# A change to a kernel

A Trainium2 kernel in Tile. Each change is traced through the code before it is run; then its result is given, and at the end why.

## The inputs

From the reference program:

~~~python
D_MODEL = 2048
BATCH = 1
SEQ = 256
DEPTH = 1
HEAD_DIM = 128
NSA_HEADS = 8
NSA_KV_HEADS = 2
CMP_LEN = 32
CMP_STRIDE = 16
CMP_HIDDEN = 2 * HEAD_DIM
SEL_BLOCK = 64
SEL_TOP_N = 16
NSA_WINDOW = 512
NSA_Q_CHUNK = 64
SWA_HEADS = 8
SWA_KV_HEADS = 2
SWA_WINDOW = 128
MOBA_HEADS = 8
MOBA_KV_HEADS = 2
MOBA_BLOCK = 256
MOBA_TOP_K = 3
MOBA_Q_CHUNK = 16
BAND_BLOCK = 128
N_BUCKETS = 32
BUCKET_MAX_DIST = 128
TOTAL_HEADS = NSA_HEADS + SWA_HEADS + MOBA_HEADS
N_BRANCHES = 3
MIX_WIDTH = NSA_HEADS * HEAD_DIM
D_FF = 4 * D_MODEL
RMS_EPS = 1e-6
NEG_INF = -1e30
FORCE_SCORE = 1e30
TINY = 1e-30
SPLIT_POINTS = tuple(int(v) for v in np.cumsum(SPLIT_SIZES)[:-1])
D_IN = sum(SPLIT_SIZES)
DEPTH_2 = 2
CHUNK = 64
Q_BLOCK = 128
NORM_EPS = 1e-6
A_HEADS = 8
A_HEAD_DIM = 128
IDX_HEADS = 16
IDX_DIM = 64
TOPK_MAX = 256
POOL_WINDOWS = (2, 4, 8, 16)
POOL_GROUP = 256
POOL_WIDTH = POOL_GROUP * len(POOL_WINDOWS)
C_HEADS = 8
Q_LORA = 512
KV_LORA = 256
QK_NOPE = 128
QK_ROPE = 64
def setup_inputs(seed=0):
    out = dict(first_inputs(seed))
    for name, value in second_inputs(seed + 1).items():
        if name != "x":
            out[name + "_2"] = value
    return out
def setup_inputs(seed=0):
    import zlib
    import numpy as np
    out = dict(_drawn_inputs(seed))
    spreads = {}
    factors = {'swa_sinks': 4.01,
     'norm_mix': 3.519,
     'q_norm_g_2': 8.0,
     'kv_norm_g_2': 4.335,
     'lru_ba_2': 200.0,
     'lru_bx_2': 153.408,
     'lru_conv_b_2': 64.0,
     'lru_wa_2': 35.768,
     'lru_lambda_2': 26.432,
     'lru_conv_w_2': 8.0,
     'lru_wx_2': 8.0}
    for name, (base, spread) in spreads.items():
        noise = np.random.default_rng([zlib.crc32(name.encode()), seed]).standard_normal(out[name].shape)
        drawn = base * np.exp(spread * noise) if base else spread * noise
        out[name] = jnp.asarray(drawn.astype(out[name].dtype))
    for name, factor in factors.items():
        out[name] = (out[name] * factor).astype(out[name].dtype)
    return out
~~~

## The kernel

This version passes the check below. Parts that the changes do not touch are left out, as marked.

~~~python
# ... lines 1 to 5 stand in the diff
import concourse.tile as tile
from concourse import mybir
from concourse.bass_utils import run_bass_kernel_spmd
F32 = mybir.dt.float32
F32R = mybir.dt.float32r
BF16 = mybir.dt.bfloat16
I32 = mybir.dt.int32
AF = mybir.ActivationFunctionType
ALU = mybir.AluOpType
AX = mybir.AxisListType
P = 128
T = 256
DM = 2048
KT = DM // P
# ... lines 20 to 28 stand in the diff
    groups = []
    fs = list(fs)
    ks = ks or list(range(k0, k0 + nk))
    if nk >= 16:
        while head and len(fs) >= 4:
            four, fs = fs[:4], fs[4:]
            flat = [(k, f) for k in ks for f in four]
            groups.append((four, [flat[i:i + 16] for i in range(0, len(flat), 16)]))
            head = False
        for f in fs:
            flat = [(k, f) for k in ks]
            groups.append(([f], [flat[i:i + 16] for i in range(0, len(flat), 16)]))
    else:
        per = 16 // nk
        for i in range(0, len(fs), per):
# ... lines 44 to 48 left out
            groups.append((some, [flat]))
    return groups
def pack_w(w, groups):
# ... lines 52 to 54 left out
    for _, chunks in groups:
        for ch in chunks:
            ks = np.array([k for k, _ in ch])
            fs = np.array([f for _, f in ch])
            outs.append(t[ks, :, fs, :].transpose(1, 0, 2).reshape(P, len(ch) * P))
# ... lines 60 to 113 left out
GA = chunk_specs(16, [8, 9, 10, 11, 12, 13, 16, 17] + list(range(0, 8)))
# ... lines 115 to 127 left out
GCD = chunk_specs(16, list(range(7, 15)) + list(range(7)) + list(range(15, 23)))
GQU = chunk_specs(4, range(12))
GKU = chunk_specs(2, range(8))
def host_arrays(i):
# ... lines 132 to 154 left out
    cw1 = np.asarray(i["cmp_w1"])[0].reshape(2, 4, 8, P, 256)
# ... lines 156 to 177 left out
    a["wCD"] = pack_w(cols, GCD)
# ... lines 179 to 188 left out
    v = {"norm_mix": i["norm_mix"][0], "norm_mlp": i["norm_mlp"][0], "norm_final": i["norm_final"],
# ... lines 190 to 204 left out
class Kern:
    def __init__(self, ctx, tc, I, out, dbg=None, stop=None):
        self.tc, self.nc, self.I, self.out = tc, tc.nc, I, out
        self.dbg_out = dbg or {}
        self.stop = stop
        tp = lambda name, **k: ctx.enter_context(tc.tile_pool(name=name, **k))
        self.cp = tp("cp", bufs=1)
        self.wp = tp("wp", bufs=2)
        self.ap = tp("ap", bufs=NACT)
        self.ep = tp("ep", bufs=2)
        self.sp = tp("sp", bufs=4)
        self.dp = tp("dp", bufs=1, space=bass.MemoryType.DRAM)
# ... lines 217 to 223 stand in the diff
    def act_tile(self, dt=F32, name="a"):
        return self.ap.tile([P, 512], dt, tag="act", name=name, bufs=NACT)
    def tmp(self, w=T, tag="u", bufs=4, dt=F32):
        return self.ep.tile([P, w], dt, tag=tag, name=tag, bufs=bufs)
    def small(self, w, tag, bufs=3):
        return self.sp.tile([P, w], F32, tag=tag, name=tag, bufs=bufs)
# ... lines 230 to 232 left out
        return self.pp.tile([P, 512], F32, tag="ps", name="ps_s", bufs=2)
# ... lines 234 to 236 left out
        return self.pp.tile([P, 512], F32, tag="po", name="ps_o", bufs=1)
    def vec(self, name, f):
        o, w = VEC[name]
        return self.vecs[:, o + f:o + f + 1]
# ... lines 241 to 260 stand in the diff
            self.nc.sync.dma_start(q[i], ap[:, i * 512:(i + 1) * 512])
        return q
    def raw_chunk(self, ap, w=2048):
# ... lines 264 to 284 stand in the diff
        fs, chunks = group
# ... lines 286 to 299 stand in the diff
                first, last = seen[f] == 0, seen[f] == tot[f] - 1
                mm = nc.tensor.matmul
                if f in direct:
                    mm(ps[f][:, 0:T], lhsT=h, rhs=x[:, 0:T], start=first, stop=False)
                    mm(ps[f][:, 0:T], lhsT=h, rhs=x[:, T:2 * T], start=False, stop=False)
                    mm(ps[f][:, 0:T], lhsT=l, rhs=x[:, 0:T], start=False, stop=last)
                elif first:
                    mm(ps[f], lhsT=h, rhs=x, start=True, stop=False)
                    mm(ps[f][:, T:2 * T], lhsT=l, rhs=x[:, 0:T], start=False, stop=last)
                else:
                    mm(ps[f][:, T:2 * T], lhsT=l, rhs=x[:, 0:T], start=False, stop=False)
                    mm(ps[f], lhsT=h, rhs=x, start=False, stop=last)
                seen[f] += 1
        out = []
        for f in fs:
            e = evac(f, ps[f])
            if e is not None and next(e, e) is not e:
                out.append(e)
# ... lines 318 to 321 left out
    def linear(self, groups, w, a, evac, k0=0, norm=None, rate=0.0, c=0, direct=()):
        rest = []
        for i, g in enumerate(groups):
            n = len(g[1])
            early = norm is not None and i < 2
            some = self.group(g, [w[c + j] for j in range(n)], a, evac, k0, norm.pre if early and i == 0 else None,
                              direct, early)
            c += n
            if early:
                rest += some
                if i == 0:
                    norm.stats()
                if i == min(1, len(groups) - 1):
                    norm.finish()
                    for e in rest:
# ... lines 337 to 342 stand in the diff
            self.credit -= 1.0
            while self.side:
                try:
                    next(self.side[0])
# ... lines 347 to 349 left out
    def drain_to(self, left):
        while len(self.side) > left:
            for _ in self.side.pop(0):
                pass
    def drain(self):
        while self.side:
            for _ in self.side[0]:
# ... lines 357 to 359 left out
    def sum_ps(self, ps, out=None):
        t0 = self.tmp(tag="t0", bufs=3)
        self.nc.scalar.copy(t0, ps[:, T:2 * T])
        u = self.tmp(tag="u", bufs=4) if out is None else out
        self.tt(u, ps[:, 0:T], t0, ADD)
        return u
    def linear_tok(self, w, nk, cols, ngrp, a, evac, rate=0.0):
# ... lines 367 to 370 left out
        for g in range(ngrp):
            ps = {(th, s): self.acc_ps() for th in range(2) for s in range(sub)}
            for c in range(nk // per):
                wh, wl = self.chunk(w[ci])
                ci += 1
                for kk in range(per):
                    k = c * per + kk
                    st, sp = k == 0, k == nk - 1
                    for th in range(2):
                        h = a[k][:, th * P:(th + 1) * P]
                        l = a[k][:, T + th * P:T + (th + 1) * P]
                        for s in range(sub):
                            o = kk * cols + s * 512
                            nc.tensor.matmul(ps[th, s], lhsT=h, rhs=wh[:, o:o + 512], start=st, stop=False)
                            nc.tensor.matmul(ps[th, s], lhsT=h, rhs=wl[:, o:o + 512], start=False, stop=False)
                            nc.tensor.matmul(ps[th, s], lhsT=l, rhs=wh[:, o:o + 512], start=False, stop=sp)
                if c < nk // per - 1:
                    self.step(rate)
            for (th, s), p in ps.items():
                evac(th, g * sub + s, p)
            self.step(rate)
    def narrow(self, w_ap, n, a, sel):
        nc = self.nc
        raw = self.raw_chunk(w_ap, KT * n)
        ps = self.s_ps()
        for i in range(2):
            wt = self.act_tile(F32R, "wnar")
            r3 = raw[:, i * 8 * n:(i + 1) * 8 * n].rearrange("p (k n) -> p k n", n=n)
            w3 = wt[:, :16 * n].rearrange("p (k n) -> p k n", n=2 * n)
            nc.scalar.copy(w3[:, :, 0:n], r3)
            self.tt(w3[:, :, n:2 * n], r3, w3[:, :, 0:n].bitcast(F32), SUB)
# ... lines 402 to 407 left out
        for th in range(2):
            for part in range(2):
                o = part * T + th * P
                nc.tensor.matmul(po[:, th * n:(th + 1) * n], lhsT=z[0:2 * n, o:o + P],
                                 rhs=self.cst[0:2 * n, sel:sel + n], start=(part == 0), stop=(part == 1))
        return po
    def stat(self, st, src, scale=None):
        sq = self.tmp(tag="sq", bufs=3)
        if scale is None:
            self.nc.scalar.activation(sq, src, AF.Square)
        else:
            self.nc.scalar.activation(sq, src, AF.Square, scale=scale)
        if st[1] is not None:
            if st[0] is None:
                st[0] = self.ep.tile([P, T], F32, tag="nacc", name="nacc", bufs=2)
                self.nc.gpsimd.tensor_copy(st[0], st[1])
            else:
                self.tt(st[0], st[0], st[1], ADD, self.nc.gpsimd)
        st[1] = sq
# ... lines 427 to 445 stand in the diff
        return r
    def over_partitions(self, r, warm=0):
# ... lines 448 to 454 stand in the diff
        if warm:
# ... lines 456 to 468 stand in the diff
            pass
# ... lines 470 to 493 stand in the diff
        return n
    def softmax(self, qk, row, add, sink=None, gate=None, guard=True):
        nc = self.nc
        ps = self.s_ps()
        n = len(qk)
        for i, (q, k) in enumerate(qk):
            nc.tensor.matmul(ps[:, 0:T], lhsT=q[:, P:T], rhs=k, start=(i == 0), stop=(i == n - 1))
        for i, (q, k) in enumerate(qk):
            nc.tensor.matmul(ps[:, T:T + P], lhsT=q[:, 0:P], rhs=k[:, 0:P], start=(i == 0), stop=(i == n - 1))
        lg = self.tmp(384, "lg", 2)
        mx, den = self.small(2, "mx"), self.small(2, "den")
        add1, add0 = add
        self.stt(lg[:, 0:T], ps[:, 0:T], row[:, 1:2], add1, MUL, ADD)
        self.stt(lg[:, T:T + P], ps[:, T:T + P], row[:, 0:1], add0, MUL, ADD)
        nc.vector.tensor_reduce(out=mx[:, 1:2], in_=lg[:, 0:T], axis=AX.X, op=MAX, negate=True)
        nc.vector.tensor_reduce(out=mx[:, 0:1], in_=lg[:, T:T + P], axis=AX.X, op=MAX, negate=True)
        if sink is not None:
            self.ts(mx, mx, sink[1], None, MIN)
# ... lines 512 to 514 left out
        if sink is not None:
            es = self.small(2, "es")
            nc.scalar.activation(es, mx, AF.Exp, bias=sink[0])
            self.tt(den, den, es, ADD)
        if guard:
            self.ts(den, den, TINY, None, MAX)
        rd = self.small(2, "rd")
        nc.vector.reciprocal(rd, den)
        if gate is not None:
            self.tt(rd, rd, gate, MUL)
        self.ts(p[:, 0:T], p[:, 0:T], rd[:, 1:2], None, MUL)
        self.ts(p[:, T:T + P], p[:, T:T + P], rd[:, 0:1], None, MUL)
        return p
    def after(self, ins):
        return self.tc.issue_after(ins.ins)
    def softmax_blocks(self, qk, row, bm, box):
        nc = self.nc
        ps = self.s_ps()
        for i, (q, k) in enumerate(qk):
            nc.tensor.matmul(ps[:, 0:T], lhsT=q[:, P:T], rhs=k, start=(i == 0), stop=False)
        nc.tensor.matmul(ps[:, P:T], lhsT=bm[:, 0:P], rhs=bm[:, P:T], start=False, stop=True)
        for i, (q, k) in enumerate(qk):
            nc.tensor.matmul(ps[:, T:T + P], lhsT=q[:, 0:P], rhs=k[:, 0:P], start=(i == 0), stop=False)
        nc.tensor.matmul(ps[:, T:T + P], lhsT=bm[:, 0:P], rhs=bm[:, P:T], start=False, stop=True)
        mx, den, rd = self.small(2, "mx"), self.small(2, "den"), self.small(2, "rd")
        p = self.tmp(384, "p", 2)
        for th, a, e in ((1, 0, T), (0, T, T + P)):
            nc.vector.tensor_reduce(out=mx[:, th:th + 1], in_=ps[:, a:e], axis=AX.X, op=MAX, negate=True)
        self.tt(mx, mx, row, MUL)
        for th, a, e in ((1, 0, T), (0, T, T + P)):
            with self.after(box["last"]):
                box["exp"] = nc.scalar.activation(p[:, a:e], ps[:, a:e], AF.Exp, bias=mx[:, th:th + 1],
                                                  scale=row[:, th:th + 1], accum_out=den[:, th:th + 1])
        nc.vector.reciprocal(rd, den)
        for th, a, e in ((1, 0, T), (0, T, T + P)):
            self.ts(p[:, a:e], p[:, a:e], rd[:, th:th + 1], None, MUL)
        return p
    def transposed(self, p):
        nc = self.nc
        pt = self.t_ps()
        for o, s in ((0, T), (P, 0), (2 * P, P)):
            nc.tensor.transpose(pt[:, o:o + P], p[:, s:s + P], self.ident)
        pts = self.tmp(384, "pts", 2)
        nc.scalar.copy(pts, pt[:, 0:384])
# ... lines 559 to 563 left out
    def heads(self, units):
        units = list(units)
        p, pts = {}, {}
        for i in range(len(units) + 2):
# ... lines 568 to 573 left out
            yield
    def out_split(self, po, dname=None):
        a = self.act_tile(F32R, "o")
        self.nc.scalar.copy(a[:, 0:T], po[:, 0:T])
        self.tt(a[:, T:2 * T], po[:, 0:T], a[:, 0:T].bitcast(F32), SUB)
        return a
    def load_x(self, pairs=range(8)):
        if pairs[0] == 0:
            self.x, self.x2 = [], []
        for i in pairs:
            t = self.act_tile(name="x")
            self.nc.sync.dma_start(t, self.I["xT"][i])
            self.x2.append(t)
            self.x += [t[:, 0:T], t[:, T:2 * T]]
    def setup(self):
        nc, I = self.nc, self.I
        self.ones = self.cp.tile([P, P], F32, tag="ones", name="ones")
        nc.gpsimd.memset(self.ones, 1.0)
# ... lines 592 to 600 stand in the diff
        nc, I = self.nc, self.I
        nc.sync.dma_start(self.cst, I["cst"])
        nc.sync.dma_start(self.vecs[:, 16:NVEC], I["vecs"][:, 16:NVEC])
    def bias_tables(self):
        nc, I = self.nc, self.I
# ... lines 606 to 620 left out
    def repeat_bias(self, h):
        with self.tc.issue_after(self.loaded.ins):
            self.nc.sync.dma_start(self.rep[h // 8][h % 8], self.gd[h:h + 1, :].to_broadcast([P, 512]))
    def toeplitz(self, h, t=None):
        if t is None:
# ... lines 626 to 632 left out
    def put(self, store, i, ps, rb=None, name="z"):
# ... lines 634 to 636 left out
        if rb is None:
            self.sum_ps(ps, d)
        else:
            u = self.sum_ps(ps)
            yield
            self.tt(d, u, rb.rb, MUL)
        return d
    def tok_evac(self, store, r, name):
        def ev(th, g, ps):
            store[th, g] = self.act_tile(name=name)
            self.nc.scalar.activation(store[th, g], ps, AF.Copy, scale=r[:, th:th + 1])
        return ev
    def compress(self, kc, vc):
        nc, I, half = self.nc, self.I, self.half
# ... lines 651 to 656 left out
        for kv, src in ((0, kc), (1, vc)):
            blk = [self.act_tile(F32R, "blk")[:, :480].rearrange("p (l m) -> p l m", l=8) for _ in range(4)]
            for n in range(2):
                s = src[:, n * T:(n + 1) * T]
                win = bass.AP(tensor=s.tensor, offset=s.offset, ap=[s.ap[0], [1, 32], [16, 15]])
                pe = cpos[:, kv * 32:(kv + 1) * 32].unsqueeze(2).to_broadcast([P, 32, 15])
                bt = self.act_tile(name="bt")
                b3 = bt[:, :480].rearrange("p (l c) -> p l c", l=32)
                self.tt(b3, win, pe, ADD)
                for i, b in enumerate(blk):
                    hi, src3 = b[:, :, n * 15:(n + 1) * 15], b3[:, i * 8:(i + 1) * 8, :]
                    nc.scalar.copy(hi, src3)
# ... lines 669 to 681 stand in the diff
                    low = (hp[0:30, 0:256], blk[c][:, l8, 0:30], wl[:, w])
                    for i, (o, lhs, rhs) in enumerate((big, low) if l == 0 else (low, big)):
                        nc.tensor.matmul(o, lhsT=lhs, rhs=rhs, start=(l == 0 and i == 0), stop=(l == 31 and i == 1))
                yield
            hs = self.act_tile(name="hsum")
            nc.vector.tensor_copy(hs[0:60, 0:256], hp[0:60, 0:256])
            h2 = self.s_ps()
            for jh in range(2):
                nc.tensor.matmul(h2[:, jh * 30:(jh + 1) * 30], lhsT=hs[0:60, jh * P:(jh + 1) * P],
                                 rhs=self.cst[0:60, C_S30:C_S30 + 30], start=True, stop=True)
            hid = self.cp.tile([P, 2, 30], F32, tag=f"hid{kv}", name=f"hid{kv}")
            nc.scalar.activation(hid.rearrange("p j m -> p (j m)"), h2[:, 0:60], AF.Gelu_apprx_tanh)
            ps = self.s_ps()
            if kv == 0:
# ... lines 696 to 712 left out
            yield
    def scores_cmp(self, qa, rs, gs, toe, box):
# ... lines 715 to 718 left out
        for th in range(2):
# ... lines 720 to 729 left out
            for i in range(4):
                bias = toe[i].rearrange("p (h s) -> p h s", h=2)[:, :, s0:T:16]
                self.stt(l3[:, 2 * i:2 * i + 2, 0:nk], p3[:, 2 * i:2 * i + 2, 0:nk], rs[:, th:th + 1], bias, MUL, ADD)
            mx = self.small(8, "mxc", 1)
            nc.vector.tensor_reduce(out=mx, in_=l3, axis=AX.X, op=MAX)
            self.tt(l3, l3, mx.unsqueeze(2).to_broadcast([P, 8, 15]), SUB)
# ... lines 736 to 741 left out
            den = self.small(8, "denc", 1)
            nc.vector.tensor_reduce(out=den, in_=e3, axis=AX.X, op=ADD)
            self.ts(den, den, TINY, None, MAX)
            rd = self.small(8, "rdc", 1)
# ... lines 746 to 748 left out
        yield
        pct = box["pct"] = self.act_tile(name="pct")
        pt = self.t_ps()
        for g in range(2):
            for th in range(2):
                nc.tensor.transpose(pt[:, g * T + th * P:g * T + (th + 1) * P],
                                    pc[:, th * T + g * P:th * T + (g + 1) * P], self.ident)
        nc.scalar.copy(pct, pt)
# ... lines 757 to 774 stand in the diff
        self.bias_tables()
        toe = {}
        def bias_a():
            for h in range(8):
                self.repeat_bias(h)
                if h % 2:
                    yield
# ... lines 782 to 785 left out
            yield
        self.side = [self.compress(kv[0], kv[1]), bias_a()]
        self.linear(GA[2:], I["wA"], hs, a_evac, c=c, rate=0.6)
        va = {}
        self.linear_tok(I["wAv"], KT, 512, 1, hs, self.tok_evac(va, r, "va"), rate=0.6)
        ga = self.narrow(I["wAg"], 24, hs, C_S24)
        gs = self.cp.tile([P, 2, 24], F32, tag="gs", name="gs")
        for th in range(2):
            nc.scalar.activation(gs[:, th, :], ga[:, th * 24:(th + 1) * 24], AF.Sigmoid, scale=r[:, th:th + 1])
        oa, ob, oc = [], [], []
        box = {}
        def unit_a(h, m):
            g, b = h // 4, 32 * (h % 4)
            kk, tb = (kv[2] if m == 1 else kv[4]), half(toe, h)
            def first():
                return self.softmax([(half(qa, h), kk[:, g * T:(g + 1) * T])], rs, (tb, tb[:, P:T]),
                                    gate=gs[:, :, h * 3 + m])
            def second(pts):
                if m == 1:
                    box["po"] = self.o_ps()
                    nc.tensor.matmul(box["po"][:, 0:T], lhsT=self.vcr[b:b + 32, g, :],
                                     rhs=box["pct"][b:b + 32, g * T:(g + 1) * T], start=True, stop=False)
                po, vo = box["po"], (m - 1) * 256 + g * P
                self.pv(po, va[0, 0][:, vo:vo + P], va[1, 0][:, vo:vo + P], pts, False, m == 2)
                if m == 2:
                    oa.append(self.out_split(po))
# ... lines 812 to 814 left out
            return first, second
        def heads_a():
            yield from self.scores_cmp(qa, rs, gs, toe, box)
            yield from self.heads(unit_a(h, m) for h in range(8) for m in (1, 2))
        qb, kb, qc, kc, vbc = {}, {}, {}, {}, {}
        def plain(q, k):
            def ev(f, ps):
# ... lines 822 to 824 left out
            return ev
        self.side.append(heads_a())
        self.linear(GB, I["wB"], hs, plain(qb, kb), rate=1.0)
# ... lines 828 to 834 left out
        def units_bc(o, q, k, vo, h0, sinks):
            def unit(h):
                g = h // 4
                def first():
# ... lines 839 to 851 left out
        for m, o in enumerate((oa, ob, oc)):
# ... lines 853 to 855 left out
            self.linear(GG[m * 16:(m + 1) * 16], I["wG"], hs,
                        lambda f, ps: self.put(gt, f - m * 16, ps, n, name="gt"), c=m * 16, rate=0.625)
# ... lines 858 to 860 left out
            def y_evac(f, ps):
# ... lines 862 to 867 left out
                if m == 1:
                    self.tt(a, a, y, ADD)
                else:
                    self.tt(y, a, y, ADD)
                    s16[f] = self.act_tile(F32R, "s16")
                    self.split(s16[f], y)
            self.linear(GY, I["wY"][m], o, y_evac)
            if m == 0:
                acc = gt
            if m == 1:
                self.load_x()
        def res_evac(f, ps):
            self.tt(self.x[f], self.x[f], self.sum_ps(ps), ADD)
        self.linear(GSQ, I["wO"], s16, res_evac)
        self.dump("x1")
        n = self.normed("norm_mlp")
        for hf in range(2):
            hid = []
            def up_evac(f, ps):
                u = self.sum_ps(ps)
                yield
                self.tt(u, u, n.rb, MUL)
                self.stt(u, u, 0.0, u, MAX, MUL)
                a = self.act_tile(F32R, "hid")
                self.split(a, u)
                hid.append(a)
            self.linear(GUP[hf], I[f"wU{hf}"], n.hs, up_evac, norm=n if hf == 0 else None)
            self.linear(GDN[hf], I[f"wD{hf}"], hid, res_evac, k0=32 * hf)
        self.dump("x2")
    def normed_twice(self, g1, g2):
# ... lines 898 to 901 left out
        n.hs, st, st2 = [], [None, None], [None, None]
        gg = self.small(KT, "gg", 1)
        a, b = VEC[g1][0], VEC[g2][0]
        self.tt(gg, self.vecs[:, a:a + KT], self.vecs[:, b:b + KT], MUL)
        def pre(f):
            t = k.act_tile(F32R, "hs")
            k.split(t, k.x[f], gg[:, f:f + 1])
            n.hs.append(t)
# ... lines 910 to 917 stand in the diff
            n.rb1 = k.over_partitions(r1)[1]
        def rest():
            for f in range(KT):
                k.nc.scalar.activation(k.x[f], k.x[f], AF.Copy, scale=k.vec(g1, f))
                k.tt(k.x[f], k.x[f], n.rb1, MUL, k.nc.gpsimd)
                if f % 2:
                    yield
        n.pre, n.finish, n.rest, n.stats = pre, finish, rest, lambda: None
# ... lines 926 to 932 stand in the diff
            else:
                if f % 2 == 0:
# ... lines 935 to 945 stand in the diff
            self.tt(ts[f], self.half(m, f), pb, MUL)
        nc.scalar.copy(rb, pb)
        def add(f, last=False):
            if f in ts:
                self.tt(self.x[f], self.x[f], ts[f], ADD)
                return
            t, d = self.tmp(), self.half(m, f)
            if last:
                e = nc.gpsimd if f % 3 == 2 else None
                self.tt(t, d, rb, MUL, e)
                self.tt(self.x[f], self.x[f], t, ADD, e)
            else:
                self.tt(t, d, rb, MUL, nc.gpsimd if f % 3 == 2 else None)
                self.tt(self.x[f], self.x[f], t, ADD, nc.gpsimd)
        return add
    def ffn(self, l, before):
        nc, I = self.nc, self.I
        n = self.normed(f"ffn_pre{l}", before)
        hid, gate = [], {}
        def ev(f, ps):
            u = self.sum_ps(ps)
            yield
            self.tt(u, u, n.rb, MUL)
            c = self.tmp(tag="cv", bufs=4)
            nc.scalar.activation(c, u, AF.Identity, bias=self.vec(f"cb{l}", f), scale=self.vec(f"cw{l}2", f))
            self.stt(c[:, 1:T], u[:, 0:T - 1], self.vec(f"cw{l}1", f), c[:, 1:T], MUL, ADD)
            self.stt(c[:, 2:T], u[:, 0:T - 2], self.vec(f"cw{l}0", f), c[:, 2:T], MUL, ADD)
# ... lines 973 to 975 left out
            else:
                self.tt(c, c, gate[f - 32], MUL)
                a = self.act_tile(F32R, "hid")
                self.split(a, c)
                hid.append(a)
        self.linear(GF_UP, I[f"wFU{l}"], n.hs, ev, norm=n)
        return self.out_linear(GF_DN, I[f"wFD{l}"], hid, f"ffn_post{l}")
    def mixer_ab(self):
        nc, I, half = self.nc, self.I, self.half
        n = self.normed_twice("norm_final", "mix_pre0")
        hs = n.hs
        qi, q, k, u8, ki = {}, {}, {}, {}, {}
        def ev(f, ps):
# ... lines 989 to 1003 left out
        for th in range(2):
            self.ts(wi[:, th], wp[:, th * 16:(th + 1) * 16], r[:, th:th + 1], (64 ** -0.5) * (16 ** -0.5), MUL, MUL)
        msk = self.act_tile(name="msk")[:, 0:384]
        def select():
# ... lines 1008 to 1024 left out
            for a, e in ((T, T + P), (0, T)):
                for it in range(8):
                    t8 = self.small(8, "t8")
# ... lines 1028 to 1037 left out
        def unit(h):
            def first():
# ... lines 1040 to 1081 left out
        last = None
        for i, g in enumerate(POOL_ORDER):
# ... lines 1084 to 1088 left out
            last = this
# ... lines 1090 to 1096 left out
    def rotary(self):
        nc = self.nc
        pi = self.act_tile(I32, "posi")[:, 0:T]
        nc.sync.dma_start(pi, self.I["pos"].to_broadcast([P, T]))
        rp = self.act_tile(name="rp")
        ang, kk = rp[:, 0:T], rp[:, T:2 * T]
        nc.vector.tensor_copy(ang, pi)
        self.ts(ang, ang, self.cst[:, C_FR:C_FR + 1], None, MUL)
        magic = 12582912.0
        self.ts(kk, ang, 1.0 / (2 * math.pi), magic, MUL, ADD)
        self.ts(kk, kk, magic, None, SUB)
        rest = 2 * math.pi
        for part in range(4):
            if part < 3:
                e = math.floor(math.log2(abs(rest)))
                cpart = math.floor(rest * 2.0 ** (7 - e)) * 2.0 ** (e - 7)
            else:
                cpart = float(np.float32(rest))
            rest -= cpart
            self.stt(ang, kk, -cpart, ang, MUL, ADD)
        fpi = float(np.nextafter(np.float32(math.pi), np.float32(0)))
        self.ts(ang, ang, fpi, -fpi, MIN, MAX)
        cssn = self.act_tile(name="cssn")
        cs, sn = cssn[:, 0:T], cssn[:, T:2 * T]
        nc.scalar.activation(sn, ang, AF.Sin, scale=self.cst[:, C_SG:C_SG + 1])
        self.stt(kk, ang, -1.0, ang, MUL, MAX)
        self.ts(kk, kk, -1.0, math.pi / 2, MUL, ADD)
        last = nc.scalar.activation(cs, kk, AF.Sin)
        swap = self.act_tile(name="swap")[:, 0:P]
        for i in range(4):
            nc.gpsimd.tensor_copy(swap[:, i * 32:(i + 1) * 32], self.ident[:, (i ^ 1) * 32:(i ^ 1) * 32 + 32])
        def rope(x, o):
            ps = self.s_ps()
            nc.tensor.matmul(ps[:, 0:T], lhsT=swap, rhs=x, start=True, stop=True)
            t = self.tmp()
            self.tt(t, ps[:, 0:T], sn, MUL)
            self.tt(o, x, cs, MUL)
            return self.tt(o, o, t, ADD)
        return rope, last
    def lru_decay(self):
        nc = self.nc
        lo, lw = VEC["lam"]
        lam = self.vecs[:, lo:lo + lw]
        ab = self.small(8, "lab", 1)
        self.stt(ab, lam, -1.0, lam, MUL, MAX)
        ex = self.small(8, "lex", 1)
        nc.scalar.activation(ex, ab, AF.Exp, scale=-1.0)
        z = self.small(8, "lz", 1)
        self.ts(z, ex, 2.0, None, ADD)
        nc.vector.reciprocal(z, z)
        self.tt(z, z, ex, MUL)
        z2 = self.small(8, "lz2", 1)
        self.tt(z2, z, z, MUL)
        s8 = self.cp.tile([P, 8], F32, tag="s8", name="s8")
        self.ts(s8, z2, 1.0 / 17, 1.0 / 15, MUL, ADD)
        for n in (13, 11, 9, 7, 5, 3, 1):
            self.tt(s8, s8, z2, MUL)
            self.ts(s8, s8, 1.0 / n, None, ADD)
        self.tt(s8, s8, z, MUL)
        self.ts(ab, lam, -1.0, 0.0, MUL, MAX)
        self.stt(s8, s8, 2.0, ab, MUL, ADD)
        self.ts(s8, s8, -8.0, None, MUL)
# ... lines 1159 to 1164 stand in the diff
        stq, stk = [None, None], [None, None]
        def conv(i):
            if i % 2 == 0:
                xc[i // 2] = self.act_tile(name="xc")
            x, o = half(xl, i), half(xc, i)
            nc.scalar.activation(o, x, AF.Identity, bias=self.vec("lcb", i), scale=self.vec("lcw3", i))
            for t in range(3):
                d = 3 - t
                if t < POOL_TAPS:
                    u = self.tmp(tag="cv", bufs=4)
                    nc.gpsimd.tensor_scalar(out=u[:, d:T], in0=x[:, 0:T - d], scalar1=self.vec(f"lcw{t}", i),
                                            scalar2=None, op0=MUL)
                    self.tt(o[:, d:T], o[:, d:T], u[:, d:T], ADD, nc.gpsimd)
                else:
                    self.stt(o[:, d:T], x[:, 0:T - d], self.vec(f"lcw{t}", i), o[:, d:T], MUL, ADD)
        def ev(f, ps):
            if f < 4:
                self.stat(stq, (yield from self.put(cq, f, ps, n, name="cq")))
            elif f < 6:
                self.stat(stk, (yield from self.put(ckv, f - 4, ps, n, name="ckv")))
            elif f < 7:
                yield from self.put(kx, 0, ps, n, name="kx")
            elif f < 15:
                yield from self.put(xl, f - 7, ps, n, name="xl")
                conv(f - 7)
            else:
# ... lines 1191 to 1197 stand in the diff
                rqk[key] = self.norm_of(st, n_ * P)
                for f in range(n_):
                    a = self.act_tile(F32R, "hqk")
                    self.split(a, half(src, f), self.vec(gname, f))
                    dst.append(a)
                yield
            box["rope"](half(kx, 0), kr)
        c = self.linear(GCD[:5], I["wCD"], hs, ev, norm=n)
# ... lines 1206 to 1214 stand in the diff
                ps = self.s_ps()
                for j in range(2):
                    nc.tensor.matmul(ps[:, j * T:(j + 1) * T], lhsT=lw[j * 2 + i // 4][:, i % 4 * P:(i % 4 + 1) * P],
                                     rhs=half(xc, i), start=True, stop=True)
                with self.after(last):
                    nc.scalar.activation(half(gr, i), ps[:, 0:T], AF.Sigmoid, bias=self.vec("lba", i))
                    sg = nc.scalar.activation(half(gi, i), ps[:, T:2 * T], AF.Sigmoid, bias=self.vec("lbx", i))
                self.tt(half(gi, i), half(gi, i), half(xc, i), MUL, nc.gpsimd)
                if i % 2:
                    yield
            for i in range(8):
# ... lines 1226 to 1228 left out
                with self.after(sg):
                    nc.scalar.activation(a, th, AF.Exp, scale=s8[:, i:i + 1])
                    tn = nc.scalar.activation(th, th, AF.Tanh, scale=s8[:, i:i + 1])
                a2 = self.tmp()
                nc.scalar.activation(a2, a, AF.Square)
                self.stt(th, a2, 1.0, th, ADD, MUL)
                if i % 2:
                    yield
            for i in range(8):
                sq, th = self.tmp(tag="cv", bufs=4), half(gr, i)
                self.ts(sq, th, -1.0, 2.0 ** -116, MUL, MAX)
                with self.after(tn):
                    box["last"] = nc.scalar.activation(sq, sq, AF.Sqrt)
                self.stt(th, th, -(2.0 ** -116), sq, ALU.is_le, MUL)
                self.tt(half(gi, i), half(gi, i), th, MUL, nc.gpsimd)
                if i % 2:
                    yield
        self.side = [recurrence()]
        c = self.linear(GCD[5:12], I["wCD"], hs, ev, c=c, rate=RR)
        self.drain()
        self.side = [latents()]
        c = self.linear(GCD[12:YG], I["wCD"], hs, ev, c=c, rate=YR)
        self.drain()
        qn, kn, v = {}, {}, {}
        self.linear(GQU, I["wQU"], hq, lambda f, ps: self.put(qn, f, ps, name="qn"))
        self.linear(GKU, I["wKU"], hk, lambda f, ps: self.put(kn, f, ps, rqk["k"], name="kn"))
        self.linear_tok(I["wKV"], 2, 1024, 1, hk, self.tok_evac(v, rqk["k"].r, "v"))
        qr = {}
        for i in range(4):
            if i % 2 == 0:
                qr[i // 2] = self.act_tile(name="qr")
            rope_end = box["rope"](half(qn, 8 + i), half(qr, i))
        rs = self.cp.tile([P, 2], F32, tag="rs", name="rs3")
        self.ts(rs, rqk["q"].r, 192 ** -0.5, None, MUL)
        bm = self.act_tile(BF16, "bm")
        nc.gpsimd.tensor_copy(bm[:, 0:P], self.ident)
        nc.gpsimd.tensor_copy(bm[:, P:2 * P], self.cst[:, C_CM + T:C_CM + T + P])
        o16 = []
        def unit(h):
            b = 64 * (h % 2)
            def first():
                qk = [(half(qn, h), half(kn, h)), (half(qr, h // 2)[b:b + 64, :], kr[b:b + 64, :])]
                return self.softmax_blocks(qk, rs, bm, box)
            def second(pts):
# ... lines 1273 to 1275 left out
                o16.append(self.out_split(po))
                with self.after(rope_end):
                    nc.vector.tensor_tensor_scan(out=half(gr, h), data0=half(at, h), data1=half(gi, h), initial=0.0,
                                                 op0=MUL, op1=ADD)
            return first, second
        def gelu(i, before):
            y = half(yg, i)
            with self.after(before):
                return nc.scalar.activation(y, y, AF.Gelu_apprx_tanh)
        for i in range(2):
            box["last"] = gelu(i, box["last"])
        self.side = [self.heads(unit(h) for h in range(8))]
        c = self.linear(GCD[YG:19], I["wCD"], hs, ev, c=c, rate=YH)
        self.drain()
        self.linear(GCD[19:20], I["wCD"], hs, ev, c=c)
        for i in range(8):
            if i > 1:
                gelu(i, box["exp"])
            y = half(yg, i)
            self.tt(y, half(gr, i), y, MUL)
            a = self.act_tile(F32R, "dl")
            self.split(a, y)
            o16.append(a)
# ... lines 1299 to 1305 left out
    def run(self):
        self.setup()
        self.block1()
        add = self.mixer_ab()
        add = self.ffn(0, add)
        self.dump("x5")
        add = self.mixer_cd(add)
        self.dump("x6")
        add = self.ffn(1, add)
        for f in range(KT):
            add(f, True)
            if f % 2:
                self.nc.sync.dma_start(self.out[f // 2], self.x2[f // 2])
def build(nc, arrays, dbg=None, stop=None):
    I = {n: nc.dram_tensor(n, a.shape, mybir.dt.from_np(a.dtype), kind="ExternalInput").ap() for n, a in arrays.items()}
    out = nc.dram_tensor("outT", (8, P, 512), F32, kind="ExternalOutput").ap()
    D = {n: nc.dram_tensor(n, s, F32, kind="ExternalOutput").ap() for n, s in (dbg or {}).items()}
    with tile.TileContext(nc, schedule_with_timeline_sim=True) as tc, ExitStack() as ctx:
        Kern(ctx, tc, I, out, D, stop).run()
def kernel(**inputs):
# ... lines 1326 to 1330 left out
    return np.ascontiguousarray(o.transpose(3, 0, 2, 1).reshape(1, T, DM))
~~~

## The check

Each version is built for the chip and then run in the instruction-level simulator with its race detector on. The run must end, and the outputs must be finite and agree with the reference within bounds. A version can fail by a data race, a semaphore race, a deadlock, NaN or inf, wrong values, a read of memory that it has not written, or a refusal by the build. The simulator fills memory that was never written with NaN and refuses most reads of bytes that still belong to an earlier tile. Tile gives a tile its slot at its first write; tiles of one tag take their slots in the order in which the code first writes them, while other ready work may be reordered; a deadlock over slots is found when the kernel is built.

## Change 1, to the kernel above

~~~diff
--- before.py
+++ after.py
@@ -1,5 +1,5 @@
 import math
-from contextlib import ExitStack
+from contextlib import ExitStack, nullcontext
 import numpy as np
 import concourse.bacc as bacc
 import concourse.bass as bass
@@ -20,9 +20,10 @@
 NEG = -1e30
 TINY = 1e-30
 NACT = 56
-POOL_TAPS = 2
-YG, YR, YH, RR = 14, 1.0, 2.0, 1.7
-WARM = (24, 3, 5)
+ORDERED = {mybir.EngineType.Activation, mybir.EngineType.DVE}
+POOL_TAPS = 1
+YG, YR, YH, RR = 13, 1.0, 2.0, 1.3
+WARM = (14, 3, 5)
 EPS = 1e-6
 ADD, SUB, MUL, MAX, MIN = ALU.add, ALU.subtract, ALU.mult, ALU.max, ALU.min
 def chunk_specs(nk, fs, k0=0, head=True, ks=None):
@@ -217,7 +218,8 @@
         ps = bass.MemoryType.PSUM
         self.pp = tp("pp", bufs=1, space=ps)
         self.side, self.credit = [], 0.0
-        self.first = True
+        self.chain, self.splits = [], []
+        self.first = 2
     def dbg(self, name, ap):
         if name in self.dbg_out:
             self.nc.sync.dma_start(self.dbg_out[name], ap)
@@ -241,20 +243,23 @@
     def tt(self, out, a, b, op, eng=None):
         return (eng or self.nc.vector).tensor_tensor(out=out, in0=a, in1=b, op=op)
     def stt(self, out, a, s, b, op0, op1):
-        self.nc.vector.scalar_tensor_tensor(out=out, in0=a, scalar=s, in1=b, op0=op0, op1=op1)
+        return self.nc.vector.scalar_tensor_tensor(out=out, in0=a, scalar=s, in1=b, op0=op0, op1=op1)
     def ts(self, out, a, s1, s2, op0, op1=None):
         if op1 is None:
             return self.nc.vector.tensor_scalar(out=out, in0=a, scalar1=s1, scalar2=None, op0=op0)
         else:
             self.nc.vector.tensor_scalar(out=out, in0=a, scalar1=s1, scalar2=s2, op0=op0, op1=op1)
-    def split(self, a, src, g=None):
+    def split(self, a, src, g=None, quick=False):
         nc = self.nc
         if g is None:
             nc.scalar.copy(a[:, 0:T], src)
             self.tt(a[:, T:2 * T], src, a[:, 0:T].bitcast(F32), SUB)
         else:
-            nc.scalar.activation(a[:, 0:T], src, AF.Copy, scale=g)
-            self.stt(a[:, T:2 * T], src, g, a[:, 0:T].bitcast(F32), MUL, SUB)
+            if quick:
+                high = self.ts(a[:, 0:T], src, g, None, MUL)
+            else:
+                high = nc.scalar.activation(a[:, 0:T], src, AF.Copy, scale=g)
+            return high, self.stt(a[:, T:2 * T], src, g, a[:, 0:T].bitcast(F32), MUL, SUB)
     def quarters(self, ap, name):
         q = [self.act_tile(name=name) for _ in range(4)]
         for i in range(4):
@@ -264,21 +269,27 @@
         raw = self.wp.tile([P, 2048], F32, tag="raw", name="raw", bufs=3)
         self.nc.sync.dma_start(raw[:, :w], ap)
         return raw
-    def chunk(self, ap, parts=1):
+    def chunk(self, ap, before=(), behind=None):
         nc = self.nc
         raw = self.wp.tile([P, 2048], F32, tag="raw", name="raw", bufs=3)
         wh = self.wp.tile([P, 2048], F32R, tag="wh", name="wh", bufs=2)
         wl = self.wp.tile([P, 2048], F32R, tag="wl", name="wl", bufs=2)
+        parts = max(1, len(before))
         n = 2048 // parts
         if parts == 1 or not self.first:
             self.loaded = nc.sync.dma_start(raw, ap)
         for i in range(parts):
             s = slice(i * n, (i + 1) * n)
+            if before:
+                before[i]()
             if parts > 1 and self.first:
                 nc.sync.dma_start(raw[:, s], ap[:, s])
-            nc.scalar.copy(wh[:, s], raw[:, s])
-            self.tt(wl[:, s], raw[:, s], wh[:, s].bitcast(F32), SUB)
-        self.first = False
+            with ExitStack() as later:
+                for ins in behind[i] if behind else ():
+                    later.enter_context(self.after(ins))
+                nc.scalar.copy(wh[:, s], raw[:, s])
+                self.tt(wl[:, s], raw[:, s], wh[:, s].bitcast(F32), SUB)
+        self.first = max(0, self.first - 1)
         return wh, wl
     def group(self, group, aps, a, evac, k0=0, pre=None, direct=(), late=False):
         nc = self.nc
@@ -286,14 +297,11 @@
         ps = {f: self.acc_ps() for f in fs}
         seen = {f: 0 for f in fs}
         tot = {f: sum(1 for c in chunks for _, g in c if g == f) for f in fs}
-        done = set()
-        for ch, ap in zip(chunks, aps):
-            wh, wl = self.chunk(ap, 1 if pre is None else 4)
-            if pre is not None:
-                for k, _ in ch:
-                    if k not in done:
-                        done.add(k)
-                        pre(k - k0)
+        for c, (ch, ap) in enumerate(zip(chunks, aps)):
+            new = [] if pre is None else sorted({k for k, _ in ch})
+            with self.tc.manual_schedule(engines=ORDERED) if new and self.first else nullcontext():
+                wh, wl = self.chunk(ap, [lambda k=k: pre(k - k0) for k in new],
+                                    self.behind() if c == 1 and self.chain else None)
             for j, (k, f) in enumerate(ch):
                 h, l = wh[:, j * P:(j + 1) * P], wl[:, j * P:(j + 1) * P]
                 x = a[k - k0]
@@ -337,6 +345,10 @@
                         next(e, None)
             self.step(rate)
         return c
+    def behind(self):
+        out = [list(ins) for ins in self.chain] + [list(self.splits[1])] * 4
+        self.chain = []
+        return out[:4]
     def step(self, rate):
         self.credit += rate
         while self.credit >= 1.0:
@@ -427,19 +439,23 @@
     def mean_sq(self, st, n, r=None):
         nc = self.nc
         ps = self.s_ps()
-        for i in range(2):
+        for i, part in enumerate(st):
             for th in range(2):
-                nc.tensor.matmul(ps[:, 2 * i + th:2 * i + th + 1], lhsT=st[i][:, th * P:(th + 1) * P],
+                nc.tensor.matmul(ps[:, 2 * i + th:2 * i + th + 1], lhsT=part[:, th * P:(th + 1) * P],
                                  rhs=self.ones[:, 0:1], start=True, stop=True)
-        ms0 = self.small(2, "ms0")
-        self.ts(ms0, ps[:, 0:2], 1.0 / n, EPS if r is None else 0.0, MUL, ADD)
         ms = self.small(2, "ms")
-        self.stt(ms, ps[:, 2:4], 1.0 / n, ms0, MUL, ADD)
+        last = self.ts(ms, ps[:, 0:2], 1.0 / n, EPS if r is None else 0.0, MUL, ADD)
+        if len(st) > 1:
+            ms0, ms = ms, self.small(2, "ms0")
+            last = self.stt(ms, ps[:, 2:4], 1.0 / n, ms0, MUL, ADD)
         if r is not None:
             self.tt(ms, ms, r, MUL)
             self.tt(ms, ms, r, MUL)
             self.ts(ms, ms, EPS, None, ADD)
-        return ms
+        return ms, last
+    def summed(self, st):
+        self.tt(st[0], st[0], st[1], ADD, self.nc.gpsimd)
+        return st[:1]
     def rsqrt(self, ms):
         r = self.small(2, "r", bufs=6)
         self.nc.gpsimd.tensor_tensor(out=r, in0=ms, in1=self.mhalf, op=ALU.pow)
@@ -448,7 +464,7 @@
         nc = self.nc
         dg = self.tmp(tag="sq", bufs=3)
         for th in range(2):
-            self.ts(dg[:, th * P:(th + 1) * P], self.ident, r[:, th:th + 1], None, MUL)
+            last = self.ts(dg[:, th * P:(th + 1) * P], self.ident, r[:, th:th + 1], None, MUL)
         pb = self.s_ps()
         nc.tensor.matmul(pb[:, 0:T], lhsT=self.ones, rhs=dg, start=True, stop=True)
         rb = self.ep.tile([P, T], F32, tag="rb", name="rb", bufs=3)
@@ -456,13 +472,13 @@
             self.warm(warm, dg)
         else:
             nc.scalar.copy(rb, pb[:, 0:T])
-        return pb[:, 0:T], rb
+        return pb[:, 0:T], rb, last
     def warm(self, n, a, w=T):
         ps = self.t_ps()
         for i in range(n):
             self.nc.tensor.matmul(ps[:, 0:w], lhsT=a[:, 0:P], rhs=a, start=True, stop=True)
     def rstd(self, st, n):
-        r = self.rsqrt(self.mean_sq(st, n))
+        r = self.rsqrt(self.mean_sq(self.summed(st), n)[0])
         return r, self.over_partitions(r)[1]
     def norm_of(self, st, width):
         class N:
@@ -470,24 +486,25 @@
         n = N()
         n.r, n.rb = self.rstd(st, width)
         return n
-    def normed(self, gname, before=None, at_once=False):
+    def normed(self, gname, before=None):
         k = self
         class N:
             pass
         n = N()
-        n.hs, st = [], [None, None]
+        n.hs, n.splits, st = [], [], [None, None]
         def pre(f):
             if before is not None:
                 before(f)
             a = k.act_tile(F32R, "hs")
-            k.split(a, k.x[f], k.vec(gname, f))
+            n.splits.append(k.split(a, k.x[f], k.vec(gname, f), f == 0 and bool(k.chain)))
+            k.splits = n.splits
             n.hs.append(a)
-            if before is None or at_once:
+            if before is None:
                 k.stat(st, k.x[f])
         def finish():
             n.r, n.rb = k.rstd(st, DM)
         def stats():
-            if before is not None and not at_once:
+            if before is not None:
                 for f in range(KT):
                     k.stat(st, k.x[f])
         n.pre, n.finish, n.stats = pre, finish, stats
@@ -592,9 +609,10 @@
         self.mhalf = self.cp.tile([P, 2], F32, tag="mhalf", name="mhalf")
         nc.gpsimd.memset(self.mhalf, -0.5)
         self.warm(WARM[0], self.ones, P)
+        nc.scalar.copy(self.small(2, "t8"), self.ones[:, 0:2])
         self.vecs = self.cp.tile([P, NVEC], F32, tag="vecs", name="vecs")
         nc.sync.dma_start(self.vecs[:, 0:16], I["vecs"][:, 0:16])
-        self.load_x(range(2))
+        self.load_x(range(1))
         self.cst = self.cp.tile([P, C_END], F32, tag="cst", name="cst")
         self.ident = self.cst[:, C_ID:C_ID + P]
     def late_setup(self):
@@ -669,13 +687,13 @@
                     self.tt(b[:, :, 30 + n * 15:45 + n * 15], src3, hi.bitcast(F32), SUB)
             hp = self.s_ps()
             for c in range(4):
-                raw = self.raw_chunk(I["cw1"][kv * 4 + c])
+                raw = self.quarters(I["cw1"][kv * 4 + c], "cwr")
                 for l8 in range(8):
                     l = c * 8 + l8
                     w = slice(l8 % 2 * 256, (l8 % 2 + 1) * 256)
                     if l8 % 2 == 0:
                         wh, wl = self.act_tile(F32R, "cwh"), self.act_tile(F32R, "cwl")
-                        two = raw[:, l8 * 256:(l8 + 2) * 256]
+                        two = raw[l8 // 2]
                         nc.scalar.copy(wh, two)
                         self.tt(wl, two, wh.bitcast(F32), SUB)
                     big = (hp[0:60, 0:256], blk[c][:, l8, 0:60], wh[:, w])
@@ -757,18 +775,21 @@
     def block1(self):
         nc, I, half = self.nc, self.I, self.half
         def early(f):
-            if f % 4 == 0 and f < 12:
-                self.load_x(range(f // 2 + 2, f // 2 + 4))
+            if f in (1, 3, 5, 7):
+                self.load_x([(f + 1) // 2])
+            if f == 8:
+                self.load_x(range(5, 8))
             if f == 8:
                 self.late_setup()
-        n = self.normed("norm_mix", early, True)
+        n = self.normed("norm_mix", early)
         hs = n.hs
         qa, kv = {}, {}
         def a_evac(f, ps):
             if f < 8:
                 return self.put(qa, f, ps, name="qa")
             return self.put(kv, f - 8, ps, n, name="kva")
-        c = self.linear(GA[:2], I["wA"], hs, a_evac, norm=n)
+        with self.tc.manual_schedule(engines={mybir.EngineType.SP}):
+            c = self.linear(GA[:2], I["wA"], hs, a_evac, norm=n)
         r = n.r
         rs = self.cp.tile([P, 2], F32, tag="rs", name="rs")
         self.ts(rs, r, 128 ** -0.5, None, MUL)
@@ -910,8 +931,8 @@
             k.stat(st, k.x[f])
             k.stat(st2, k.x[f], k.vec(g1, f))
         def finish():
-            r1 = k.rsqrt(k.mean_sq(st, DM))
-            r2 = k.rsqrt(k.mean_sq(st2, DM, r1))
+            r1 = k.rsqrt(k.mean_sq(k.summed(st), DM)[0])
+            r2 = k.rsqrt(k.mean_sq(k.summed(st2), DM, r1)[0])
             n.r = k.small(2, "r", bufs=6)
             k.tt(n.r, r1, r2, MUL)
             n.rb = k.over_partitions(n.r)[1]
@@ -926,7 +947,7 @@
         return n
     def out_linear(self, groups, w, a, gname):
         nc = self.nc
-        m, st = {}, [None, None]
+        m, st, last = {}, [None, None], []
         def ev(f, ps):
             if f == KT - 1:
                 d, src = self.half(m, f), ps[:, 0:T]
@@ -935,11 +956,12 @@
                     m[f // 2] = self.act_tile(name="m")
                 d = src = self.sum_ps(ps, self.half(m, f))
             self.stat(st, src)
-            nc.scalar.activation(d, src, AF.Copy, scale=self.vec(gname, f))
+            last.append(nc.scalar.activation(d, src, AF.Copy, scale=self.vec(gname, f)))
         self.linear(groups, w, a, ev, direct=(KT - 1,))
-        ms = self.mean_sq(st, DM)
+        ms, mean = self.mean_sq(st, DM)
         self.warm(WARM[1], st[1])
-        pb, rb = self.over_partitions(self.rsqrt(ms), WARM[2])
+        pb, rb, spread = self.over_partitions(self.rsqrt(ms), WARM[2])
+        self.chain = [(last[-1], mean), (last[-1], spread)]
         ts = {}
         for f in range(2):
             ts[f] = self.tmp()
@@ -1159,6 +1181,9 @@
         return s8
     def mixer_cd(self, before):
         nc, I, half = self.nc, self.I, self.half
+        box = {}
+        s8 = self.lru_decay()
+        box["rope"], last = self.rotary()
         n = self.normed("mix_pre1", before)
         hs = n.hs
         cq, ckv, kx, xl, yg, xc = {}, {}, {}, {}, {}, {}
@@ -1191,7 +1216,6 @@
                 yield from self.put(yg, f - 15, ps, n, name="yg")
         kr = self.act_tile(name="kr")[:, 0:T]
         rqk, hq, hk = {}, [], []
-        box = {}
         def latents():
             yield
             for key, st, n_, src, gname, dst in (("q", stq, 4, cq, "q_norm", hq), ("k", stk, 2, ckv, "kv_norm", hk)):
@@ -1206,9 +1230,6 @@
         gr, gi, at = {}, {}, {}
         lw = self.quarters(I["lruw"], "lw")
         def recurrence():
-            s8 = self.lru_decay()
-            box["rope"], last = self.rotary()
-            yield
             for i in range(8):
                 if i % 2 == 0:
                     gr[i // 2], gi[i // 2] = (self.act_tile(name=nm) for nm in ("gr", "gi"))
~~~

### Trace

1. The hunks, in diff order.
   - Imports: `nullcontext` is added.
   - Constants: `ORDERED` is new. `POOL_TAPS` goes 2→1, `YG` 14→13, `RR` 1.7→1.3, `WARM[0]` 24→14.
   - `__init__`: adds `chain` and `splits`; `first` becomes 2.
   - `stt` returns its instruction. `split` gains `quick` and returns a pair.
   - `chunk` and `group`: `pre` calls run inside the chunk, part by part (tags raw, wh, wl). There are optional issue edges from `behind`, and ACT/DVE manual order while `first` is nonzero.
   - `mean_sq` takes one or two parts; `summed` adds on GpSimd; `over_partitions` returns a third value.
   - `normed` loses `at_once`.
   - `setup`: adds a small copy with tag t8 and loads only pair 0.
   - `compress`: cw1 goes through four act tiles in place of raw.
   - `block1`: new load points, SP manual order.
   - `normed_twice` and `out_linear` follow the new signatures; `chain` is filled.
   - `mixer_cd`: `lru_decay` and `rotary` move ahead of `normed`.

2. Chunk and pre. A head group has `four` features and 16 k values, so 64 entries in four chunks of 16, each with 4 new k. Then `parts` = 4 and n = 512. Part i runs `before[i]()`, which appends `hs[4c+i]`. The matmuls read `a[k - k0]` only after `chunk` returns, so chunk 0 reads hs 0..3 and the last chunk reads hs 12..15, all written. `lambda k=k` binds each k. Part i loads, copies and subtracts the same slice s, and the four slices cover columns 0..2047.

3. `self.loaded`. With `first` 2, chunks 0 and 1 use part loads and do not set it. Chunk 2 sees `first` 0 and sets it. `repeat_bias` runs long after that. Closed.

4. Does every x tile arrive before its split? Setup loads pair 0, giving x[0], x[1]. f=1 loads pair 1 (x[2..3]), f=3 pair 2, f=5 pair 3, f=7 pair 4 (x[8..9]), and f=8 pairs 5..7. `before(f)` precedes the split, and each x[f] is in the list by then. Only `pairs[0] == 0` resets the lists, which among these loads happens in setup. The sequence is complete.

5. Statistics. `normed` in block1 now defers `stat` to `stats()`, called after group 0 and before `finish`. `summed` needs st[0] set, which takes two `stat` calls; DM has 16, the q latent 4, the kv latent 2. All operands are SBUF, legal for GpSimd. With one part, columns 0:2 of the bank are written and read. With two, 0:4 are written, and `ms0, ms = ms, self.small(2, "ms0")` then computes part1/n + (part0/n + EPS). The value is right in both forms.

6. Could a returned value be None where `after` reads `.ins`? `ts` returns nothing when op1 is given, so `last` is None for one part, but those callers take only `[0]`. In `out_linear`, st has two parts and `last` comes from `stt`, which now returns. `spread` comes from `ts(..., None, MUL)`, which returns. `splits[1]` holds an activation and an `stt`. All are instructions.

7. `behind`. At c == 1 the list is [chain0, chain1, splits[1], splits[1]], four entries for four parts. The argument is evaluated after chunk 0, so `splits` has four pairs. Every edge points to an instruction traced earlier, so it cannot make a cycle with trace order. Manual ACT/DVE order covers only the first two chunks of block1, where `chain` is empty; its order and the SP order are code order, and every consumer follows its loads in the code.

8. `quick` uses a DVE `tensor_scalar` from SBUF to an F32R tile with a per-partition scalar, the same product as the activation. Legal and equal.

9. Slots of tag act (56). In `compress`: 8 x, 16 hs, 4 qa, 5 kv, 4 blk, 4 cwr, cwh, cwl come to about 43. In `mixer_cd` with rotary ahead: 8 x, 8 m, 16 hs and 4 rotary come to 36. Neither reaches 56. `two = raw[l8 // 2]` gives quarters 0..3 for l8 0..7, the columns that the old slice named.

10. Rotary and decay moved. `s8`, `last` and `box["rope"]` are assigned before `recurrence`, `latents` and the attention read them. `recurrence` still yields in its loops, so it stays a generator. `POOL_TAPS` 1 sends tap 1 to the `stt` branch with the same arithmetic.

11. `YG`. `GCD = chunk_specs(16, list(range(7, 15)) + list(range(7)) + list(range(15, 23)))` has 23 features: group 0 = 7..10, groups 1..4 = 11..14, groups 5..11 = 0..6, group 12 = 15, group 13 = 16, group 19 = 22. `GCD[12:YG]` used to be groups 12 and 13, features 15 and 16, yg indices 0 and 1. Now it is group 12 alone, index 0.

12. Who reads yg next? Before `GCD[YG:19]` stands `for i in range(2): box["last"] = gelu(i, box["last"])`, untouched by the diff. `gelu(1)` takes `y = half(yg, 1)` and runs `nc.scalar.activation(y, y, ...)`. By the pairing shown for `xc`, `qr` and `m`, index 1 is columns T:2T of the tile that index 0 opened. `put` for feature 15 fills only columns 0:T.

13. Could another line have written columns T:2T first? The only writer is `yield from self.put(yg, f - 15, ...)` at f=16, now in group 13, inside `GCD[YG:19]`, traced after the gelu loop. `drain()` before the loop runs only latents. No memset covers the tile. Tile orders accesses by trace order, so the activation reads first and the f=16 evacuation overwrites it later.

14. Afterwards `if i > 1: gelu(...)` skips index 1, so feature 16 would also miss its Gelu and be multiplied raw. That is a second consequence, met later than the read.

15. Weighing. The chunk rewrite, issue edges, statistics and slots close. The early `gelu(1)` is certain on every schedule: it reads half of an act tile that nothing has written under that tile, in a slot reused from earlier tiles. The simulator is expected to stop at that read, before wrong values can be compared.

Verdict before the run: it reads memory that it has not written, or goes out of bounds (chance of passing: 3 in 100).

### Result

The version read memory that it had not written, or went out of bounds.

~~~text
RuntimeError: Attempt to read data for sbuf tensor yg_22962 (id: 3156) accessed memory that's potentially conflicting with
  - m_21483 (line 227, 
~~~

## Trying a fix

Steps 11 to 14 found this fault. The message names the read tensor yg_22962 (id 3156), potentially conflicting with m_21483 (line 227), and is cut there. `YG` 13 requires one early Gelu, index 0, with the later loop taking index 1 as well; deriving both bounds from `YG` keeps them paired.

~~~diff
--- before.py
+++ after.py
@@ -1304,5 +1304,5 @@
             with self.after(before):
                 return nc.scalar.activation(y, y, AF.Gelu_apprx_tanh)
-        for i in range(2):
+        for i in range(YG - 12):
             box["last"] = gelu(i, box["last"])
         self.side = [self.heads(unit(h) for h in range(8))]
@@ -1311,5 +1311,5 @@
         self.linear(GCD[19:20], I["wCD"], hs, ev, c=c)
         for i in range(8):
-            if i > 1:
+            if i >= YG - 12:
                 gelu(i, box["exp"])
             y = half(yg, i)
~~~

Feature 15 is evacuated before the early `gelu(0)`, and features 16 to 22 before the last loop, so each of the eight halves is written, then passed through Gelu exactly once. No tile is added, and `box["exp"]` is set by the drained heads. The remaining risk is a fault hidden by this one, in the simulator's later checks. It looks modest, as the run had already got past `rotary`'s writes. Chance of passing: 88 in 100.

The patched version passed the check.

The run confirms that the patched version passes the check; it was not run on a chip. The patch cures the fault: `gelu(1)` now comes after feature 16 is evacuated, and runs once. `YG` = 13 and the rest of the change stay. What it gives up is the place of index 1's Gelu before the heads; it now follows `box["exp"]`. The two hunks were tested only together.

## Why change 1 failed

The deciding rule is the check's: the simulator refuses most reads of bytes that still belong to an earlier tile, this activation's read among them. That the second half of the first `yg` tile went unwritten comes from the code, though the storing line of `put` is left out.

With `YG` = 14, the kernel evacuated features 15 and 16 before the loop over two indices, so both halves that the loop read were written.

A chip would be harmed (not run): by the code, feature 16's evacuation overwrites the early result, `if i > 1` never repeats index 1, and its raw value goes into the product, so wrong values result.

The trace in hindsight. The trace's forecast was right. Steps 11 to 13 decided it. Step 12 inferred the pairing of `yg` from other stores, as `put`'s line is left out; the result supports it.

Step 9 is false in "5 kv": features 8 to 13, 16 and 17 give eight halves in `kv` tiles 0, 1, 2 and 4, so four tiles, and the corrected sum is 42, not 43. It also omits `bt`, `hsum` and any tiles in left-out lines. Its 36 for `mixer_cd` counts only the start, without the later `lw`, `xl`, `xc`, `gr`, `gi` and others, so that it stays below 56 was partly a guess; the patched version, which builds and passes, shows that the moved rotary and the quarters fit.

Step 14's missing Gelu for feature 16 needed its own edit: shortening the early loop alone would have left index 1 raw.

To carry over. When a constant that splits a list of groups between two calls changes, list which features each call now writes and compare them with every fixed-range loop, and every fixed bound, that reads them between the calls or after.
